# A change to a kernel

A Trainium2 kernel in Tile for eight cores. Each change is traced through the code before it is run; then its result is given, and at the end why.

## The inputs

From the reference program:

~~~python
D_MODEL = 1024
BATCH = 1
SEQ = 256
DEPTH = 1
ATT_HEADS = 8
ATT_HEAD_DIM = 64
ATT_QK_WIDTH = ATT_HEADS * 2 * ATT_HEAD_DIM
ATT_V_WIDTH = ATT_HEADS * 2 * ATT_HEAD_DIM
BLOCK_Q = 128
SSM_WIDTH = 512
SSM_GROUP = 16
SSM_GROUPS = SSM_WIDTH // SSM_GROUP
SSM_STATE = 64
DT_MIN = 0.001
DT_MAX = 0.1
N_BRANCH = 2
IN_WIDTH = 2 * ATT_QK_WIDTH + ATT_V_WIDTH + SSM_WIDTH + N_BRANCH * D_MODEL
N_GROUPS = 4
EXPERTS_PER_GROUP = 8
N_EXPERTS = N_GROUPS * EXPERTS_PER_GROUP
EXPERT_FF = 256
TOP_K_INNER = 2
PLE_DIM = 256
EPS = 1e-6
kernel_name = 'hybrid_s5_diffattn_hiermoe_ple'
~~~

The reference program's inputs, by name, type and shape, before any split over the cores:

~~~text
x: bfloat16 [1, 256, 1024]
p: bfloat16 [1, 1, 256, 256]
attn_norm_g: bfloat16 [1, 1024]
w_in: bfloat16 [1, 1024, 5632]
b_gate: bfloat16 [1, 2048]
q_norm_g: bfloat16 [1, 2, 64]
k_norm_g: bfloat16 [1, 2, 64]
lam_qk: bfloat16 [1, 4, 64]
subln_g: bfloat16 [1, 128]
w_attn_up: bfloat16 [1, 1024, 1024]
ssm_lam_re: bfloat16 [1, 32, 64]
ssm_lam_im: bfloat16 [1, 32, 64]
ssm_log_step: bfloat16 [1, 32]
ssm_b_re: bfloat16 [1, 32, 64, 16]
ssm_b_im: bfloat16 [1, 32, 64, 16]
ssm_c_re: bfloat16 [1, 32, 16, 64]
ssm_c_im: bfloat16 [1, 32, 16, 64]
ssm_d: bfloat16 [1, 32, 16]
w_glu: bfloat16 [1, 512, 512]
b_glu: bfloat16 [1, 512]
w_ssm_up: bfloat16 [1, 512, 1024]
w_out: bfloat16 [1, 1024, 1024]
ffn_norm_g: bfloat16 [1, 1024]
w_router_group: bfloat16 [1, 1024, 4]
b_router_group: bfloat16 [1, 4]
w_router_expert: bfloat16 [1, 4, 1024, 8]
b_router_expert: bfloat16 [1, 4, 8]
w_exp_gate: bfloat16 [1, 4, 8, 1024, 256]
w_exp_up: bfloat16 [1, 4, 8, 1024, 256]
w_exp_down: bfloat16 [1, 4, 8, 256, 1024]
ple_norm_g: bfloat16 [1, 1024]
w_ple_gate: bfloat16 [1, 1024, 1024]
w_ple: bfloat16 [1, 256, 1024]
~~~

## The kernel

This version passes the check below. Parts that the changes do not touch are left out, as marked.

~~~python
import math
from concourse import mybir, bass
from concourse.masks import make_identity
BF = mybir.dt.bfloat16
F16 = mybir.dt.float16
F32 = mybir.dt.float32
I32 = mybir.dt.int32
ACT = mybir.ActivationFunctionType
OP = mybir.AluOpType
AX = mybir.AxisListType.X
GROUPS = [list(range(8))]
EPS = 1e-6
TWO_PI = 6.283185
MAGIC = 12582912.0
def input_shard_spec():
    ab = ("core_a", "core_b")
    abh = ("core_a", "core_b", "hbm")
    spec = {
        "w_attn_up": (None, abh, None),
        "w_exp_gate": (None, ab, "hbm", None, None),
        "w_exp_up": (None, ab, "hbm", None, None),
        "w_exp_down": (None, ab, "hbm", None, None),
# ... lines 23 to 32 left out
def kernel(tc, ins, outs):
    nc = tc.nc
    with (
        tc.manual_schedule(engines={mybir.EngineType.PE, mybir.EngineType.DVE, mybir.EngineType.Activation, mybir.EngineType.SP, mybir.EngineType.Pool}),
        tc.sbuf_pool(name="sb", bufs=1) as sb,
        tc.sbuf_pool(name="wk", bufs=1) as wk,
        tc.psum_pool(name="ps", bufs=1) as pp,
    ):
        _body(tc, nc, ins, outs, sb, wk, pp)
def _body(tc, nc, ins, outs, sb, wk, pp):
    V, S, G, T = nc.vector, nc.scalar, nc.gpsimd, nc.tensor
    def t(name, shape, dt=F32):
        return sb.tile(shape, dt, name=name)
    def tsh(name, tag, shape, dt=F32):
        return sb.tile(shape, dt, name=name, tag=tag)
    def ps(name, tag, shape, dt=F32):
        return pp.tile(shape, dt, name=name, tag=tag)
    SYNC = mybir.DependencyInfo(mybir.DependencyClass.Sync, mybir.DependencyReason.DATA)
    ORDER = mybir.DependencyInfo(mybir.DependencyClass.NoSync, mybir.DependencyReason.DATA)
    def after(inst, prev, info=ORDER):
        tc.add_manual_dep(inst.ins, prev.ins.name, info, reason="order")
    def vec(name):
        return ins[name][:]
    zt_ = t("zt_", [128, 512], BF)
    V.memset(zt_[:], 0.0)
    warm = ps("warm", "f", [128, 512])
    def heat(dst, n):
        for _ in range(n):
            T.matmul(dst, lhsT=zt_[:, 0:128], rhs=zt_[:, 0:dst.shape[-1]], start=True, stop=True, skip_group_check=True)
# ... lines 62 to 69 left out
    rows = t("rows", [10, 128], BF)
# ... lines 71 to 73 left out
    idb = t("idb", [128, 128], BF)
    iot = t("iot", [128, 256])
    mask = t("mask", [128, 384], BF)
# ... lines 77 to 91 left out
    S.dma_start(out=rowsA[:], in_=vec("attn_norm_g")[0].rearrange("(k p) -> k p", p=128))
    S.dma_start(out=lsg[:], in_=vec("ssm_log_step"))
    S.dma_start(out=rowsL[2:4, :], in_=vec("ssm_lam_im")[0].rearrange("(j g) s -> j (g s)", g=2))
    S.dma_start(out=rowsL[0:2, :], in_=vec("ssm_lam_re")[0].rearrange("(j g) s -> j (g s)", g=2))
# ... lines 96 to 100 left out
    lqp = t("lqp", [128, 2, 64])
# ... lines 102 to 115 left out
    def load(dst, src):
        d = nc.sync.dma_start(out=dst, in_=src)
        if len(ring) >= depth[0]:
            after(d, ring[-depth[0]], SYNC)
        ring.append(d)
        if small and (len(ring) % 2 == 0 or 4 <= len(ring) < 9):
            small.pop(0)()
        return d
    def sm_(dst, src):
        return lambda: nc.sync.dma_start(out=dst, in_=src)
# ... lines 126 to 167 left out
    for kh in range(2):
        for e in range(4):
            depth[0] = 2 if kh == 1 and e >= 1 else 3
            for o, nm in ((0, "w_exp_gate"), (256, "w_exp_up")):
                load(wgu[:, e, 4 * kh:4 * kh + 4, o:o + 256], vec(nm)[0, 0, e].rearrange("(k p) f -> p k f", p=128)[:, 4 * kh:4 * kh + 4])
    depth[0] = 3
    def load_wd(e, f):
        return load(wd[:, e, f], vec("w_exp_down")[0, 0, e].rearrange("(k p) f -> p k f", p=128)[:, f])
    for e, f in ((0, 0), (1, 0), (2, 0), (3, 0), (0, 1)):
        load_wd(e, f)
    idh = t("idh", [128, 128], F16)
    V.tensor_copy(out=idh[:], in_=idb[:])
    idf = t("idf", [128, 128])
    V.tensor_copy(out=idf[:], in_=idb[:])
    onesm = t("onesm", [128, 128], BF)
    V.memset(onesm[:], 1.0 / 128.0)
    nhalf = t("nhalf", [128, 2])
    V.memset(nhalf[:], -0.5)
    one = t("one", [128, 1])
# ... lines 187 to 194 left out
    KS = (0, 1, 2, 7, 6, 5, 3, 4)
    LS = (7, 6, 0, 1, 2, 5, 3, 4)
# ... lines 197 to 200 left out
    lre, lim = colL[:, 0:2], colL[:, 2:4]
    xA = ps("xA", "AA", [128, 2, 1024], BF)
    xD = ps("xD", "d", [128, 512], BF)
    xE = ps("xE", "e", [128, 512], BF)
    xb = [xA[:, 0, 0:512], xA[:, 1, 0:512], xD[:], xE[:]]
    def xT(k):
        return xb[k // 2][:, 256 * (k % 2):256 * (k % 2) + 256]
# ... lines 208 to 227 left out
    X = t("X", [128, 2, 2])
    Y = t("Y", [128, 2, 2])
# ... lines 230 to 237 left out
    buh = t("buh", [128, 2, 2, 256], F16)
    sin_, cos_ = snh[:, 0], snh[:, 1]
    pr = tsh("pr", "sh0", [128, 4, 2, 256], F16)
    wgp = tsh("wgp", "sh4", [128, 4, 4, 128], BF)
    sel = t("sel", [128, 2, 32], BF)
    upt = t("upt", [128, 2, 128], BF)
    def hi_a(k):
        S.activation(hi[:, k], xT(k), ACT.Copy, scale=ga[:, k:k + 1])
    def hi_v(k):
        V.tensor_scalar(out=hi[:, k], in0=xT(k), scalar1=ga[:, k:k + 1], scalar2=None, op0=OP.mult)
    def lo_v(k):
        V.scalar_tensor_tensor(out=lo[:, k], in0=xT(k), scalar=ga[:, k:k + 1], in1=hi[:, k], op0=OP.mult, op1=OP.subtract)
    def bc2(ap):
        return ap.unsqueeze(1).to_broadcast([128, 2, 2])
    T.transpose(cA_ps[:, 0:8], rowsA[:], idb[0:8, 0:8])
    V.tensor_copy(out=ga[:], in_=cA_ps[:, 0:8])
    for k in range(8):
        T.transpose(xT(k)[:, 0:128], x[:, 0, 128 * k:128 * k + 128], idb[:])
    for k in range(8):
        T.transpose(xT(k)[:, 128:256], x[:, 1, 128 * k:128 * k + 128], idb[:])
    T.transpose(cA_ps[:, 8:12], rowsL[:], idb[0:4, 0:4])
    for g in range(2):
        T.matmul(lsp[:], lhsT=s2[:, g], rhs=lsg[:].rearrange("o (j g) -> o g j", g=2)[:, g], start=(g == 0), stop=(g == 1), skip_group_check=True)
    pj = [ps("pj0", "B0", [128, 512]), ps("pj1", "B1", [128, 512])]
    uT_ps = ps("uT_ps", "c", [64, 256])
    heat(pj[0][:], 4)
    S.activation(xs[:, 0], x[:, 0], ACT.Square, accum_out=ms[:, 0:1])
    V.scalar_tensor_tensor(out=xs[:, 1], in0=x[:, 1], scalar=1.0, in1=x[:, 1], op0=OP.mult, op1=OP.mult, accum_out=ms[:, 1:2])
    V.tensor_copy(out=colL[:], in_=cA_ps[:, 8:12])
    hi_a(0)
    S.activation(dt[:], lsp[:], ACT.Exp)
    hi_a(1)
    V.tensor_scalar(out=msn[:], in0=ms[:], scalar1=1.0 / 1024.0, scalar2=EPS, op0=OP.mult, op1=OP.add)
    V.tensor_mul(den[:], lre, lre)
    V.tensor_mul(d2[:], lim, lim)
    V.tensor_mul(mag[:], lre, dt[:])
    S.activation(mag[:], mag[:], ACT.Exp)
    V.scalar_tensor_tensor(out=fq[:], in0=lim, scalar=1.0 / (2.0 * math.pi), in1=dt[:], op0=OP.mult, op1=OP.mult)
    V.tensor_add(den[:], den[:], d2[:])
    V.tensor_scalar(out=fr[:], in0=fq[:], scalar1=MAGIC, scalar2=-MAGIC, op0=OP.add, op1=OP.add)
    V.reciprocal(out=den[:], in_=den[:])
    V.tensor_sub(fq[:], fq[:], fr[:])
    V.tensor_mul(lrd[:], lre, den[:])
    V.tensor_tensor(out=p1[:], in0=q25[:], in1=fq[:].unsqueeze(1).to_broadcast([128, 2, 2]), op=OP.add)
    V.tensor_mul(lid[:], lim, den[:])
    V.tensor_scalar(out=p2[:], in0=p1[:], scalar1=MAGIC, scalar2=-MAGIC, op0=OP.add, op1=OP.add)
    V.tensor_scalar_mul(epq[:], msn[:], EPS)
    V.tensor_sub(p1[:], p1[:], p2[:])
# ... lines 286 to 293 left out
    for i in range(2):
        for j in range(2):
            G.tensor_scalar(out=ph[:, i, j], in0=iot[:], scalar1=fq[:, j:j + 1], scalar2=0.25 * i, op0=OP.mult, op1=OP.add)
    G.memset(mkb[:], 1.0)
    G.affine_select(out=mkb[:], in_=mkb[:], pattern=mkp_b, compare_op=OP.is_ge, fill=0.0, base=0, channel_multiplier=1)
    G.affine_select(out=mkb[:], in_=mkb[:], pattern=[[-a, n] for a, n in mkp_b], compare_op=OP.is_ge, fill=0.0, base=63, channel_multiplier=-1)
    for k in KS:
        T.matmul(uT_ps[:], lhsT=w1[:, k, 384:448], rhs=hi[:, k], start=(k == KS[0]), stop=(k == KS[-1]), skip_group_check=True)
        if k == 2:
            rb_ps = ps("rb_ps", "f", [128, 256])
            for tt in range(2):
                T.matmul(rb_ps[:, 128 * tt:128 * tt + 128], lhsT=rstd[:, tt:tt + 1].to_broadcast([128, 128]), rhs=idf[:], start=True, stop=True)
    bT_ps = ps("bT_ps", "f", [64, 2, 2, 128], F16)
    def qk_pass(src, ks, first, last):
        for k in ks:
            for tt in range(2):
                T.matmul(pj[tt][:, 0:256], lhsT=src[:, k, 128 * tt:128 * tt + 128], rhs=w1[:, k, 0:256], start=(k == first), stop=(k == last), skip_group_check=True)
    S.copy(rb[:], rb_ps[:])
    lo_v(7)
    V.tensor_tensor(out=mc[:], in0=sn1[:], in1=bc2(mag[:]), op=OP.mult)
    lo_v(6)
    V.tensor_scalar_add(mc[:, 1], mc[:, 1], -1.0)
    V.tensor_scalar(out=tmp[:, 0], in0=ph[:, 0], scalar1=MAGIC, scalar2=-MAGIC, op0=OP.add, op1=OP.add)
    V.tensor_tensor(out=X[:], in0=mc[:], in1=bc2(lrd[:]), op=OP.mult)
    V.tensor_tensor(out=Y[:], in0=mc[:], in1=bc2(lid[:]), op=OP.mult)
    V.tensor_scalar(out=tmp[:, 1], in0=ph[:, 1], scalar1=MAGIC, scalar2=-MAGIC, op0=OP.add, op1=OP.add)
    V.tensor_add(cf[:, 0], X[:, 1], Y[:, 0])
    V.tensor_sub(cf[:, 1], X[:, 0], Y[:, 1])
    lo_v(0)
    for j in range(2):
        V.tensor_scalar(out=T1[:, :, j], in0=braw[:, :, j], scalar1=cf[:, 0, j:j + 1], scalar2=None, op0=OP.mult)
        V.tensor_scalar(out=T2[:, :, j], in0=braw[:, :, j], scalar1=cf[:, 1, j:j + 1], scalar2=None, op0=OP.mult)
    V.tensor_sub(bs[:, 0], T1[:, 0], T2[:, 1])
    V.tensor_add(bs[:, 1], T1[:, 1], T2[:, 0])
    for i in range(2):
        V.tensor_tensor(out=bw[:, i].rearrange("p j (g h) -> p j g h", h=16), in0=mkb[:], in1=bs[:, i].unsqueeze(2).to_broadcast([128, 2, 4, 16]), op=OP.mult)
    V.tensor_tensor(out=uT[:], in0=uT_ps[:], in1=rb[0:64], op=OP.mult)
    for k in LS[3:]:
# ... lines 332 to 341 left out
    for i, tg in ((0, "c"), (1, "f")):
        bu = ps("bu%d" % i, tg, [128, 2, 256])
        for j in range(2):
            T.matmul(bu[:, j], lhsT=bT[:, i, j], rhs=uT[:], start=True, stop=True, skip_group_check=True)
        S.activation(snh[:, i], ph[:, i], ACT.Sin, scale=TWO_PI)
        S.copy(buh[:, i], bu[:])
    qk_pass(lo, LS[3:], None, LS[-1])
    vu = ps("vu", "e", [128, 2, 128])
    for tt in range(2):
        for k in range(8):
            T.matmul(vu[:, tt], lhsT=hi[:, k, 128 * tt:128 * tt + 128], rhs=w1[:, k, 256:384], start=(k == 0), stop=(k == 7), skip_group_check=True)
    G.memset(mask[:], 0.0)
    for c0 in (0, 256):
        G.affine_select(out=mask[:, c0:c0 + 128], in_=mask[:, c0:c0 + 128], pattern=[[-1, 128]], compare_op=OP.is_ge, fill=-1e30, base=0, channel_multiplier=1)
    G.memset(on32[:], 1.0)
    G.memset(mkc[:], 1.0)
    G.affine_select(out=mkc[:], in_=mkc[:], pattern=mkp_c, compare_op=OP.is_ge, fill=0.0, base=0, channel_multiplier=1)
    G.affine_select(out=mkc[:], in_=mkc[:], pattern=[[-a, n] for a, n in mkp_c], compare_op=OP.is_ge, fill=0.0, base=15, channel_multiplier=-1)
    for i in range(2):
        G.tensor_tensor(out=cw[:, i], in0=mkc[:], in1=craw[:, i].unsqueeze(1).to_broadcast([64, 4, 64]), op=OP.mult)
    G.tensor_mul(pr[:, 3], buh[:, 0], sin_)
    c_ps = ps("c_ps", "c", [128, 4], BF)
    T.transpose(c_ps[:], rowq[:], idb[0:4, 0:4])
    qk2 = tsh("qk2", "sh6", [128, 2, 256])
    ssq = t("ssq", [128, 2, 4])
    rq = t("rq", [128, 2, 4])
    qkn = tsh("qkn", "sh5", [128, 2, 256])
    v = t("v", [128, 2, 128], F16)
    qT = tsh("qT", "sh12", [128, 256])
    kT = t("kT", [128, 256])
    colq = t("colq", [128, 4])
    qkg = t("qkg", [128, 1])
    sub8 = t("sub8", [128, 1])
    dg = t("dg", [64, 64], F16)
    cT = t("cT", [128, 3, 2, 64], F16)
    wri = t("wri", [128, 2, 2, 256], F16)
    zr = t("zr", [128, 2, 2, 256], F16)
    pq = tsh("pq", "sh1", [128, 4, 2, 256], F16)
    def scan(i, j):
        V.tensor_tensor_scan(out=zr[:, i, j], data0=mag[:, j:j + 1].to_broadcast([128, 256]), data1=wri[:, i, j], initial=0.0, op0=OP.mult, op1=OP.add)
    def g64(ap):
        return ap.rearrange("p (g d) -> p g d", d=64)
    for tt in range(2):
        S.activation(qk2[:, tt], pj[tt][:, 0:256], ACT.Square)
    S.preload_act_table_set("natural_log_exp_and_others")
    sc = ps("sc", "AA", [128, 2, 512])
    for m in range(2):
        T.matmul(sc[:, m, 0:384], lhsT=idb[:], rhs=mask[:], start=True, stop=False, skip_group_check=True)
    for tt in range(2):
        V.reduce_sum(out=ssq[:, tt], in_=g64(qk2[:, tt]), axis=AX)
    V.scalar_tensor_tensor(out=ssq[:], in0=ssq[:], scalar=1.0 / 64.0, in1=epq[:].unsqueeze(2).to_broadcast([128, 2, 4]), op0=OP.mult, op1=OP.add)
    S.activation(rq[:], ssq[:], ACT.Ln)
    S.activation(rq[:], rq[:], ACT.Exp, scale=-0.5)
    for tt in range(2):
        S.activation(v[:, tt], vu[:, tt], ACT.Copy, scale=rstd[:, tt:tt + 1])
    lq4 = lqb[:].rearrange("p (a b d) -> p a b d", a=2, b=2)
    G.tensor_mul(lqp[:], lq4[:, :, 0], lq4[:, :, 1])
    G.memset(sel[:], 0.0)
    for tt in range(2):
        G.tensor_copy(out=sel[:, tt, 16 * tt:16 * tt + 16], in_=idb[:, bass.ds(pid * 16, 16)])
    G.memset(upt[:], 1.0)
    G.affine_select(out=upt[:, 0], in_=upt[:, 0], pattern=[[1, 128]], compare_op=OP.is_gt, fill=0.0, base=0, channel_multiplier=-1)
    for q in range(4):
        G.tensor_copy(out=wgp[:, q], in_=wglu[:, q].rearrange("p (c o) -> p o c", o=4))
    V.tensor_mul(pr[:, 0], buh[:, 0], cos_)
    V.tensor_mul(pr[:, 1], buh[:, 1], sin_)
    V.tensor_add(wri[:, 0], pr[:, 0], pr[:, 1])
    V.tensor_mul(pr[:, 2], buh[:, 1], cos_)
    V.tensor_copy(out=colq[:], in_=c_ps[:])
    V.tensor_scalar(out=qkg[:], in0=colq[:, 0:1], scalar1=0.125, scalar2=colq[:, 1:2], op0=OP.mult, op1=OP.mult)
    cT_ps = ps("cT_ps", "c", [128, 2, 2, 64], F16)
    for i in range(2):
        for j in range(2):
            T.transpose(cT_ps[:, i, j], cw[:, i, 2 * j:2 * j + 2].rearrange("p g s -> p (g s)"), idh[0:64, 0:64])
    qkT = [ps("qkT0", "f", [128, 2, 128]), ps("qkT1", "d", [128, 2, 128])]
    for tt in range(2):
        V.tensor_tensor(out=g64(qkn[:, tt]), in0=g64(pj[tt][:, 0:256]), in1=rq[:, tt].unsqueeze(2).to_broadcast([128, 4, 64]), op=OP.mult)
        for a in range(2):
            T.transpose(qkT[tt][:, a], qkn[:, tt, 128 * a:128 * a + 128], idf[:])
    scan(0, 0)
    V.tensor_sub(wri[:, 1], pr[:, 2], pr[:, 3])
    for b in range(2):
        V.tensor_scalar_mul(qT[:, 128 * b:128 * b + 128], qkT[b][:, 0], qkg[:])
        S.copy(kT[:, 128 * b:128 * b + 128], qkT[b][:, 1])
        for m in range(2):
            r = slice(64 * m, 64 * m + 64)
            if b == 0:
                T.matmul(sc[:, m, 0:128], lhsT=qT[r, 0:128], rhs=kT[r, 0:128], start=False, stop=False, skip_group_check=True)
            else:
                T.matmul(sc[:, m, 128:384], lhsT=qT[r, 128:256], rhs=kT[r, 0:256], start=False, stop=True, skip_group_check=True)
    V.tensor_copy(out=cT[:, 0].rearrange("p j (q c) -> p j q c", q=4), in_=cT_ps[:, 0].rearrange("p j (c q) -> p j q c", q=4))
    for i in range(2):
        V.tensor_scalar_mul(cT[:, 1 + i].rearrange("p j (q c) -> p j q c", q=4), cT_ps[:, i].rearrange("p j (c q) -> p j q c", q=4), -1.0)
    nmx = t("nmx", [128, 2, 2])
    sm = t("sm", [128, 2, 2])
    rs = t("rs", [128, 2, 2])
    pe = t("pe", [128, 2, 384])
    wa = tsh("wa", "sh13", [128, 384])
    wb = t("wb", [128, 384], F16)
    wTs = t("wTs", [128, 3, 128], F16)
    osq = t("osq", [128, 256], BF)
    orn = t("orn", [128, 256])
    ot = t("ot", [128, 256], F16)
    lqs = t("lqs", [128, 2])
    lqe = t("lqe", [128, 2])
    nlam = t("nlam", [128, 1])
    cc_ = (slice(0, 128), slice(128, 384))
    def perm(ap):
        return ap.rearrange("p (s t q) -> p t s q", s=8, t=2)
    def nat(ap):
        return ap.rearrange("p (t s q) -> p t s q", s=8, t=2)
    def mx_(b):
        V.tensor_reduce(out=nmx[:, b], in_=sc[:, :, cc_[b]], axis=AX, op=OP.max, negate=True)
        for m in (1, 0):
            S.activation(pe[:, m, cc_[b]], sc[:, m, cc_[b]], ACT.Exp, bias=nmx[:, b, m:m + 1], accum_out=sm[:, b, m:m + 1])
    def comb(b):
        c = cc_[b]
        V.reciprocal(out=rs[:, b], in_=sm[:, b])
        V.tensor_scalar(out=wa[:, c], in0=pe[:, 1, c], scalar1=rs[:, b, 1:2], scalar2=nlam[:], op0=OP.mult, op1=OP.mult)
        V.scalar_tensor_tensor(out=wb[:, c], in0=pe[:, 0, c], scalar=rs[:, b, 0:1], in1=wa[:, c], op0=OP.mult, op1=OP.add)
    def tr(b):
        wTp = ps("wT%d" % b, "fd"[b], [128, 2, 128], F16)
        for n in range(b + 1):
            i = b + n
            T.transpose(wTp[:, n], wb[:, 128 * i:128 * i + 128], idh[:])
        V.tensor_copy(out=wTs[:, b:2 * b + 1], in_=wTp[:, 0:b + 1])
    def att(b):
        for n in range(b + 1):
            T.matmul(om[b][:, 0:128], lhsT=v[:, n], rhs=wTs[:, b + n], start=(n == 0), stop=(n == b), skip_group_check=True)
        tk = slice(128 * b, 128 * b + 128)
        S.activation(osq[:, tk], om[b][:, 0:128], ACT.Square)
        T.matmul(om[b][:, 128:256], lhsT=onesm[:], rhs=osq[:, tk], start=True, stop=True, skip_group_check=True)
        S.activation(orn[:, tk], om[b][:, 128:256], ACT.Ln, bias=epsc[:])
        S.activation(orn[:, tk], orn[:, tk], ACT.Exp, scale=-0.5)
    def fin_o(b):
        tk = slice(128 * b, 128 * b + 128)
        V.scalar_tensor_tensor(out=ot[:, tk], in0=om[b][:, 0:128], scalar=sub8[:], in1=orn[:, tk], op0=OP.mult, op1=OP.mult)
    scan(0, 1)
    scan(1, 0)
    mx_(0)
    V.reduce_sum(out=lqs[:], in_=lqp[:], axis=AX)
    S.activation(lqe[:], lqs[:], ACT.Exp)
    mx_(1)
    V.scalar_tensor_tensor(out=nlam[:], in0=lqe[:, 1:2], scalar=-0.2, in1=lqe[:, 0:1], op0=OP.add, op1=OP.subtract)
    V.tensor_scalar_mul(sub8[:], colq[:, 2:3], 0.8)
    V.tensor_scalar_mul(dg[:].rearrange("p (q c) -> p q c", q=4), idb[0:64, 0:64].rearrange("p (c q) -> p q c", q=4), colq[0:64, 3:4])
    gps = ps("gps", "e", [128, 2, 256])
    for g in range(2):
        for k in range(8):
            T.matmul(gps[:, g], lhsT=wgt[:, k, 128 * g:128 * g + 128], rhs=hi[:, k], start=(k == 0), stop=(k == 7), skip_group_check=True)
    c2_ps = ps("c2_ps", "d", [128, 10], BF)
    T.transpose(c2_ps[:], rows[:], idb[0:10, 0:10])
    om = [ps("om0", "B0", [128, 256]), ps("om1", "B1", [128, 256])]
    scan(1, 1)
    G.tensor_mul(pq[:, 1], zr[:, 1], sin_)
    cols = t("cols", [128, 10])
    V.tensor_copy(out=cols[:, 0:8], in_=c2_ps[:, 0:8])
    V.tensor_scalar_mul(cols[:, 8:10], c2_ps[:, 8:10], 0.5)
    gp = cols[:, 0:8]
    comb(0)
    V.tensor_mul(pq[:, 0], zr[:, 0], cos_)
    tr(0)
    att(0)
    y_ps = ps("y_ps", "c", [64, 256])
    T.matmul(y_ps[:], lhsT=dg[:], rhs=uT[:], start=True, stop=False)
    for j in range(2):
        T.matmul(y_ps[:], lhsT=cT[:, 0, j], rhs=pq[:, 0, j], start=False, stop=False)
    comb(1)
    V.tensor_mul(pq[:, 2], zr[:, 0], sin_)
    tr(1)
    V.tensor_mul(pq[:, 3], zr[:, 1], cos_)
    att(1)
    gx = tsh("gx", "sh7", [128, 2, 256])
    gt = t("gt", [128, 2, 256], F16)
    V.tensor_tensor(out=gx[:], in0=gps[:], in1=rb[:].unsqueeze(1).to_broadcast([128, 2, 256]), op=OP.mult)
    S.preload_act_table_set("gelu_apprx_tanh_and_others")
    for n_, (i, ci) in enumerate(((1, 1), (2, 2), (3, 2))):
        for j in range(2):
            T.matmul(y_ps[:], lhsT=cT[:, ci, j], rhs=pq[:, i, j], start=False, stop=(n_ == 2 and j == 1))
    fin_o(0)
    fin_o(1)
    pya = tsh("pya", "sh3", [128, 2, 1024], F16)
    zt = t("zt", [64, 256], F16)
    S.activation(perm(zt[:]), nat(y_ps[:]), ACT.Gelu_apprx_tanh)
    for g in range(2):
        S.activation(perm(gt[:, g]), nat(gx[:, g]), ACT.Tanh, scale=0.5, bias=cols[:, 8 + g:9 + g])
    for n in range(2):
        for tt in range(2):
            yp = ps("yp%d%d" % (n, tt), ("f", "d", "B0", "B1")[2 * n + tt], [128, 512])
            T.matmul(yp[:], lhsT=ot[:, 128 * tt:128 * tt + 128], rhs=wau[:, 512 * n:512 * n + 512], start=True, stop=True)
            o = pya[:, tt, 512 * n:512 * n + 512]
            if tt == 0:
                V.tensor_copy(out=o, in_=yp[:])
            else:
                S.copy(o, yp[:])
    for a in range(-3, 4):
        if a >= 0:
            V.tensor_add(e4[:, 32 * a:128], e4[:, 32 * a:128], idf[:, 0:128 - 32 * a])
        else:
            V.tensor_add(e4[:, 0:128 + 32 * a], e4[:, 0:128 + 32 * a], idf[:, -32 * a:128])
    zg = t("zg", [128, 4, 32], F16)
    gg = t("gg", [128, 2, 8, 32], F16)
    pgo = tsh("pgo", "sh2", [128, 8, 256], F16)
    with tc.collective(replica_groups=GROUPS, shared_outs=[zg[:], gg[:], pgo[:]], sems=3, stream="z") as cc:
        zi = cc.remote_dma_broadcast_einops(zg[:], zt[:], remote_sem=cc.sems[0], rearrange="R (q c) (S t) -> S (R c) q t", sizes=dict(q=4))
        gi = cc.remote_dma_broadcast_einops(gg[:], gt[:], remote_sem=cc.sems[1], rearrange="R p g (S t) -> S p g R t")
        oi = 0
        for j in range(4):
            oi += cc.remote_dma_broadcast_einops(pgo[32 * j:32 * j + 32], pya[:, :, 256 * j:256 * j + 256], remote_sem=cc.sems[2], rearrange="R (S p) tt c -> S (tt p) R c")
        cc.wait_inc(cc.sems[0], zi, acquire=[zg[:]])
        cc.wait_inc(cc.sems[1], gi, acquire=[gg[:]])
        cc.wait_inc(cc.sems[2], oi, acquire=[pgo[:]])
    G.dma_start(out=wrg, in_=vec("w_router_group")[0].rearrange("(j m h) n -> m j (h n)", j=4, h=2))
    for n in range(4):
        G.dma_start(out=wre[n], in_=vec("w_router_expert")[0, n].rearrange("(j m h) e -> m j (h e)", j=4, h=2))
    G.tensor_copy(out=wr[:, :, 0:4], in_=wrs[:, 0:32].rearrange("p (k n) -> p k n", n=4))
    for n in range(4):
        G.tensor_copy(out=wr[:, :, 4 + 8 * n:12 + 8 * n], in_=wrs[:, 32 + 64 * n:96 + 64 * n].rearrange("p (k n) -> p k n", n=8))
    pr_ = t("pr_", [128, 2, 1024], BF)
    G.memset(pr_[:], 0.0)
    x2_ps = ps("x2_ps", "B0", [128, 256])
    for tt in range(2):
        for j in range(4):
            T.matmul(x2_ps[32 * j:32 * j + 32, :], lhsT=sel[:, tt], rhs=x[:, tt, 256 * j:256 * j + 256], start=(tt == 0), stop=False, tile_position=(0, 32 * j), skip_group_check=True)
    mx = t("mx", [128, 256], F16)
    gl_ps = ps("gl_ps", "d", [128, 4, 32])
    bgo = bgr[:].rearrange("o (c q) -> o q c", q=4)
    for qo in range(4):
        T.matmul(gl_ps[:, qo], lhsT=bgo[:, qo], rhs=on32[:], start=True, stop=False, skip_group_check=True)
        for q in range(4):
            T.matmul(gl_ps[:, qo], lhsT=wgp[:, q, qo], rhs=zg[:, q], start=False, stop=(q == 3), skip_group_check=True)
    ge = t("ge", [128, 4, 32])
    S.activation(ge[:], gl_ps[:], ACT.Tanh, scale=0.5)
    S.preload_act_table_set("natural_log_exp_and_others")
    z2 = t("z2", [128, 4, 32], F16)
    V.scalar_tensor_tensor(out=z2[:], in0=ge[:], scalar=1.0, in1=zg[:], op0=OP.add, op1=OP.mult)
    hp = ps("hp", "c", [128, 512])
    heat(hp[:], 3)
    ys_ps = ps("ys_ps", "c", [128, 256])
    for q in range(4):
        for j in range(4):
            T.matmul(ys_ps[32 * j:32 * j + 32, :], lhsT=z2[:, q], rhs=wsu[:, q, 256 * j:256 * j + 256], start=(q == 0), stop=(q == 3), tile_position=(0, 32 * j), skip_group_check=True)
    gT = ps("gT", "AA", [128, 2, 256], F16)
    for g in range(2):
        for h in range(2):
            T.transpose(gT[:, g, 128 * h:128 * h + 128], gg[:, h, 4 * g:4 * g + 4].rearrange("p j t -> p (j t)"), idh[:])
    gs = t("gs", [128, 2, 256], F16)
    V.tensor_scalar(out=gs[:], in0=gT[:], scalar1=0.5, scalar2=0.5, op0=OP.mult, op1=OP.add)
    t1 = tsh("t1", "sh10", [128, 256], F16)
    V.scalar_tensor_tensor(out=t1[:], in0=ys_ps[:], scalar=0.5, in1=gs[:, 1], op0=OP.mult, op1=OP.mult)
# ... lines 592 to 595 left out
    V.tensor_tensor(out=t2[:], in0=ya[:], in1=gs[:, 0], op=OP.mult)
    hq0 = ps("hq0", "AA", [128, 512])
    heat(hq0[:], 2)
    V.tensor_add(mx[:], t2[:], t1[:])
    def to_cols(src, tag, nm, post):
        tp = ps(nm + "_ps", tag, [128, 2, 128], F16)
        for h in range(2):
            T.transpose(tp[:, h], src[:, 128 * h:128 * h + 128], idh[:])
        o = t(nm, [128, 2, 128], F16)
        hq = ps("hq", "AA", [128, 512])
        heat(hq[:], 2)
        post(o, tp)
        return o
    mT = to_cols(mx, "d", "mT", lambda o, tp: V.tensor_copy(out=o[:], in_=tp[:]))
    def proj(dst, src, w):
        for kk in range(8):
            jj, h = kk // 2, kk % 2
            for j in range(4):
                T.matmul(dst[32 * j:32 * j + 32, :], lhsT=src[:, h, 32 * jj:32 * jj + 32], rhs=w[:, kk, 256 * j:256 * j + 256], start=False, stop=(kk == 7), tile_position=(0, 32 * j), skip_group_check=True)
    proj(x2_ps, mT, wout)
    def row_rms(xps, nm, tag):
        sq = wk.tile([128, 256], F32, name="rsq")
        ss = t(nm + "ss", [128, 1])
        S.activation(sq[:], xps, ACT.Square, accum_out=ss[:])
        sp = ps(nm + "sp", tag, [128, 1])
        T.matmul(sp[:], lhsT=e4[:], rhs=ss[:], start=True, stop=True)
        r = t(nm + "r", [128, 1])
        S.activation(r[:], sp[:], ACT.Ln, scale=1.0 / 1024.0, bias=epsc[:])
        return r, S.activation(r[:], r[:], ACT.Exp, scale=-0.5)
    def gain_evac(gains):
        def f(o, tp):
            V.tensor_tensor(out=o[:].rearrange("p h (j t) -> p h j t", j=4), in0=tp[:].rearrange("p h (j t) -> p h j t", j=4), in1=gains.rearrange("p (j h) -> p h j", h=2).unsqueeze(3).to_broadcast([128, 2, 4, 32]), op=OP.mult)
        return f
    xh = t("xh", [128, 256], F16)
# ... lines 630 to 636 left out
    V.tensor_copy(out=hT[:], in_=hT_ps[:])
# ... lines 638 to 644 left out
    L = t("L", [32, 36])
    V.scalar_tensor_tensor(out=L[:], in0=lg_ps[:], scalar=r2[0:32], in1=brb[:], op0=OP.mult, op1=OP.add)
    V.tensor_scalar_mul(hn[:], xh[:], r2[:])
    hf = tsh("hf", "sh4", [128, 2, 1024], F16)
    ng = t("ng", [32, 1])
    V.tensor_reduce(out=ng[:], in_=L[:, 0:4], axis=AX, op=OP.max, negate=True)
    eg = t("eg", [32, 4])
    sg = t("sg", [32, 1])
    S.activation(eg[:], L[:, 0:4], ACT.Exp, bias=ng[:], accum_out=sg[:])
    pen = t("pen", [32, 4])
    V.tensor_scalar(out=pen[:], in0=L[:, 0:4], scalar1=ng[:], scalar2=0.0, op0=OP.add, op1=OP.is_lt)
    Lm = t("Lm", [32, 4, 8])
    V.scalar_tensor_tensor(out=Lm[:], in0=pen[:].unsqueeze(2).to_broadcast([32, 4, 8]), scalar=-1e30, in1=L[:, 4:36].rearrange("p (n e) -> p n e", e=8), op0=OP.mult, op1=OP.add)
    Lf = Lm[:].rearrange("p n e -> p (n e)")
    m8 = t("m8", [32, 8])
    V.max(m8[:], Lf)
    nm1 = t("nm1", [32, 1])
    V.tensor_scalar_mul(nm1[:], m8[:, 0:1], -1.0)
    ex = t("ex", [32, 32])
    ex_i = S.activation(ex[:], Lf, ACT.Exp, bias=nm1[:])
    tl2 = S.preload_act_table_set("silu_and_others")
    es = t("es", [32, 32])
    den2 = t("den2", [32, 1])
    V.scalar_tensor_tensor(out=es[:], in0=Lf, scalar=m8[:, 1:2], in1=ex[:], op0=OP.is_ge, op1=OP.mult, accum_out=den2[:])
    V.tensor_mul(den2[:], den2[:], sg[:])
    V.reciprocal(out=den2[:], in_=den2[:])
    we = t("we", [32, 32], F16)
    V.tensor_scalar_mul(we[:], es[:], den2[:])
    wf = t("wf", [128, 2, 4], F16)
    with tc.collective(replica_groups=GROUPS, shared_outs=[hf[:], wf[:]], sems=2, stream="h") as cc:
        hi_ = 0
        for j in range(4):
            hi_ += cc.remote_dma_broadcast_einops(hf[:, :, 256 * j:256 * j + 256], hn[32 * j:32 * j + 32], remote_sem=cc.sems[0], repeat="R (tt p) c -> S (R p) tt c", sizes=dict(tt=2))
        wi = cc.remote_dma_broadcast_einops(wf[:], we[:], remote_sem=cc.sems[1], rearrange="R (tt p) (S e) -> S (R p) tt e", sizes=dict(tt=2))
        cc.wait_inc(cc.sems[1], wi, acquire=[wf[:]])
        cc.wait_inc(cc.sems[0], hi_, acquire=[hf[:]])
    rk_w = ps("rk_w", "c", [128, 512])
    se = t("se", [128, 2, 4], BF)
    sei = V.tensor_single_scalar(se[:], wf[:], 0.0, op=OP.is_gt)
    psb = t("psb", [128, 2, 256], BF)
    after(load_wd(1, 1), sei, SYNC)
    load_wd(2, 1)
    load_wd(3, 1)
    after(load(psb[:], vec("p")[0, 0].rearrange("(t p) d -> p t d", p=128)), sei, SYNC)
    wple = tsh("wple", "sh8", [128, 2, 1024], BF)
    wv = vec("w_ple")[0].rearrange("(k p) f -> p k f", p=128)
    for k in range(2):
        load(wple[:, k], wv[:, k])
    wv = vec("w_ple_gate")[0].rearrange("(k p) f -> p k f", p=128)
    wpg_v = wv
    for k in range(5):
        load(wpg[:, k], wpg_v[:, k])
    heat(rk_w[:], 17)
    rk_ps = ps("rk_ps", "c", [128, 2, 4])
    T.matmul(rk_ps[:], lhsT=upt[:, 0], rhs=se[:], start=True, stop=False, skip_group_check=True)
    T.matmul(rk_ps[:, 1], lhsT=upt[:, 1], rhs=se[:, 0], start=False, stop=True, skip_group_check=True)
    ct_ps = ps("ct_ps", "AA", [1, 4])
    for tt in range(2):
        T.matmul(ct_ps[:], lhsT=upt[:, 1, 0:1], rhs=se[:, tt], start=(tt == 0), stop=(tt == 1))
    xw = ps("xw", "d", [128, 512])
    heat(xw[:], 3)
    rk = t("rk", [128, 2, 4])
    V.scalar_tensor_tensor(out=rk[:], in0=rk_ps[:], scalar=1.0, in1=se[:], op0=OP.add, op1=OP.mult)
    P = t("P", [128, 8, 32], F16)
    V.tensor_tensor(out=P[:], in0=rk[:].rearrange("p t e -> p (t e)").unsqueeze(2).to_broadcast([128, 8, 32]), in1=iot[:, 1:33].unsqueeze(1).to_broadcast([128, 8, 32]), op=OP.is_equal)
    top = t("top", [1, 1])
    V.tensor_reduce(out=top[:], in_=ct_ps[:], axis=AX, op=OP.max)
    PW = t("PW", [128, 8, 32], F16)
    V.tensor_tensor(out=PW[:], in0=P[:], in1=wf[:].rearrange("p t e -> p (t e)").unsqueeze(2).to_broadcast([128, 8, 32]), op=OP.mult)
    over = t("over", [1, 7])
    nr = t("nr", [1, 1])
    V.tensor_scalar(out=over[:], in0=iot[0:1, 32:256:32], scalar1=top[:], scalar2=0.0, op0=OP.is_lt, op1=OP.add, accum_out=nr[:])
    nri = t("nri", [1, 1], I32)
    V.tensor_copy(out=nri[:], in_=nr[:])
    Pf = P[:].rearrange("p (t e) s -> p t (e s)", t=2)
    PWf = PW[:].rearrange("p (t e) s -> p t (e s)", t=2)
    xg = tsh("xg", "sh5", [128, 8, 128], F16)
    xgt = [ps("xg%d" % i, tg, [128, 256]) for i, tg in enumerate(("e", "f", "B0", "B1"))]
    xgb = [a[:] for a in xgt]
    for k in range(8):
        for tt in range(2):
            T.matmul(xgb[k // 2][:, 128 * (k % 2):128 * (k % 2) + 128], lhsT=hf[:, tt, 128 * k:128 * k + 128], rhs=Pf[:, tt], start=(tt == 0), stop=(tt == 1), skip_group_check=True)
        if k % 2:
            o = xg[:, k - 1:k + 1].rearrange("p a b -> p (a b)")
            if k % 4 == 1:
                V.tensor_copy(out=o, in_=xgb[k // 2])
            else:
                S.copy(o, xgb[k // 2])
    pT_ps = ps("pT_ps", "d", [128, 2, 128], F16)
    for tt in range(2):
        T.transpose(pT_ps[:, tt], PWf[:, tt], idh[:])
    pT = t("pT", [128, 2, 128], F16)
    V.tensor_copy(out=pT[:], in_=pT_ps[:])
    hgu = ps("hgu", "c", [128, 512])
    for k in range(8):
        for e in range(4):
            T.matmul(hgu[32 * e:32 * e + 32, :], lhsT=xg[:, k, 32 * e:32 * e + 32], rhs=wgu[:, e, k], start=(k == 0), stop=(k == 7), tile_position=(0, 32 * e), skip_group_check=True)
    sg_ = tsh("sg_", "sh12", [128, 256])
    act = t("act", [128, 256], BF)
# ... lines 744 to 747 left out
    with tc.If(rounds > 0):
        with tc.For_i(0, rounds, 1):
            V.tensor_scalar_add(rk[:], rk[:], -32.0)
            V.tensor_tensor(out=P[:], in0=rk[:].rearrange("p t e -> p (t e)").unsqueeze(2).to_broadcast([128, 8, 32]), in1=iot[:, 1:33].unsqueeze(1).to_broadcast([128, 8, 32]), op=OP.is_equal)
            V.tensor_tensor(out=PW[:], in0=P[:], in1=wf[:].rearrange("p t e -> p (t e)").unsqueeze(2).to_broadcast([128, 8, 32]), op=OP.mult)
            for k in range(8):
                g_ps = ps("g_ps", "ef"[k % 2], [128, 128])
# ... lines 755 to 760 left out
            V.tensor_copy(out=pTr[:], in_=q_ps[:])
            u_ps = ps("u_ps", "AA", [128, 512])
            for k in range(8):
                for e in range(4):
                    T.matmul(u_ps[32 * e:32 * e + 32, :], lhsT=xg[:, k, 32 * e:32 * e + 32], rhs=wgu[:, e, k], start=(k == 0), stop=(k == 7), tile_position=(0, 32 * e), skip_group_check=True)
            S.activation(sg_[:], u_ps[:, 0:256], ACT.Silu)
            V.tensor_tensor(out=act[:], in0=u_ps[:, 256:512], in1=sg_[:], op=OP.mult)
            a_ps = ps("a_ps", "f", [128, 2, 128], BF)
            for f in range(2):
                T.transpose(a_ps[:, f], act[:, 128 * f:128 * f + 128], idb[:])
            V.tensor_copy(out=aT[:], in_=a_ps[:])
            for n in range(2):
                y_n = ps("y_n", ("B0", "B1")[n], [128, 512])
                for f in range(2):
                    for e in range(4):
                        T.matmul(y_n[32 * e:32 * e + 32, :], lhsT=aT[:, f, 32 * e:32 * e + 32], rhs=wd[:, e, f, 512 * n:512 * n + 512], start=(f == 0), stop=(f == 1), tile_position=(0, 32 * e), skip_group_check=True)
                V.tensor_copy(out=yb[:, n], in_=y_n[:])
                for tt in range(2):
                    c_n = ps("c_n", "ed"[tt], [128, 512])
                    T.matmul(c_n[:], lhsT=pTr[:, tt], rhs=yb[:, n], start=True, stop=True)
                    pmv = pr_[:, tt, 512 * n:512 * n + 512]
                    V.tensor_tensor(out=pmv, in0=c_n[:], in1=pmv, op=OP.add)
    sl = S.activation(sg_[:], hgu[:, 0:256], ACT.Silu)
    tl3 = S.preload_act_table_set("sigmoid_and_others")
    cb_ = {}
    for n in range(2):
        for tt in range(2):
            cb_[n, tt] = ps("cb%d%d" % (n, tt), ("e", "f", "AA", "d")[2 * n + tt], [128, 512])
    def carry(n, tt):
        T.matmul(cb_[n, tt][:], lhsT=idb[:], rhs=pr_[:, tt, 512 * n:512 * n + 512], start=True, stop=False, skip_group_check=True)
    carry(0, 0)
    carry(0, 1)
    V.tensor_tensor(out=act[:], in0=hgu[:, 256:512], in1=sg_[:], op=OP.mult)
    aT_ps = ps("aT_ps", "c", [128, 2, 128], BF)
    for f in range(2):
        T.transpose(aT_ps[:, f], act[:, 128 * f:128 * f + 128], idb[:])
    V.tensor_copy(out=aT[:], in_=aT_ps[:])
    carry(1, 0)
    carry(1, 1)
    yd = [ps("yd0", "B0", [128, 512]), ps("yd1", "B1", [128, 512])]
    for n in range(2):
        for f in range(2):
            for e in range(4):
                T.matmul(yd[n][32 * e:32 * e + 32, :], lhsT=aT[:, f, 32 * e:32 * e + 32], rhs=wd[:, e, f, 512 * n:512 * n + 512], start=(f == 0), stop=(f == 1), tile_position=(0, 32 * e), skip_group_check=True)
    V.tensor_copy(out=yb[:, 0], in_=yd[0][:])
    S.copy(yb[:, 1], yd[1][:])
    pm = tsh("pm", "sh2", [128, 2, 1024], BF)
    for n in range(2):
        for tt in range(2):
            T.matmul(cb_[n, tt][:], lhsT=pT[:, tt], rhs=yb[:, n], start=False, stop=True, skip_group_check=True)
            if tt == 0:
                pmi = V.tensor_copy(out=pm[:, tt, 512 * n:512 * n + 512], in_=cb_[n, tt][:])
            else:
                S.copy(pm[:, tt, 512 * n:512 * n + 512], cb_[n, tt][:])
    after(load(wpg[:, 5], wpg_v[:, 5]), pmi, SYNC)
    load(wpg[:, 6], wpg_v[:, 6])
    load(wpg[:, 7], wpg_v[:, 7])
    po_ps = ps("po_ps", "B1", [128, 2, 32])
    for k in range(2):
        for tt in range(2):
            T.matmul(po_ps[:, k], lhsT=psb[:, tt, 128 * k:128 * k + 128], rhs=sel[:, tt], start=(tt == 0), stop=(tt == 1), skip_group_check=True)
    po = t("po", [128, 2, 32], BF)
    V.tensor_copy(out=po[:], in_=po_ps[:])
    pw_ps = ps("pw_ps", "c", [128, 256])
    for k in range(2):
        for j in range(4):
            T.matmul(pw_ps[32 * j:32 * j + 32, :], lhsT=po[:, k], rhs=wple[:, k, 256 * j:256 * j + 256], start=(k == 0), stop=(k == 1), tile_position=(0, 32 * j), skip_group_check=True)
    pw = tsh("pw", "sh10", [128, 256], F16)
    V.tensor_copy(out=pw[:], in_=pw_ps[:])
    x3_ps = ps("x3_ps", "B0", [128, 256])
    T.matmul(x3_ps[:], lhsT=idf[:], rhs=x2[:], start=True, stop=False)
    pg = tsh("pg", "sh3", [128, 8, 256], BF)
    with tc.collective(replica_groups=GROUPS, shared_outs=[pg[:]], sems=1, stream="m") as cc:
# ... lines 834 to 837 left out
    hp3 = ps("hp3", "e", [128, 512])
    heat(hp3[:], 4)
    for r in range(8):
        T.matmul(x3_ps[:], lhsT=idb[:], rhs=pg[:, r], start=False, stop=(r == 7))
    x3h = t("x3h", [128, 256], F16)
    V.tensor_copy(out=x3h[:], in_=x3_ps[:])
    sq3 = wk.tile([128, 256], F32, name="rsq")
    ss3 = t("ss3", [128, 1])
    S.activation(sq3[:], x3h[:], ACT.Square, accum_out=ss3[:])
    hp4 = ps("hp4", "AA", [128, 512])
    heat(hp4[:], 2)
    tp = ps("h3T_ps", "f", [128, 2, 128], F16)
    for h in range(2):
        T.transpose(tp[:, h], x3h[:, 128 * h:128 * h + 128], idh[:])
    heat(hp4[:], 1)
    sp3 = ps("sp3", "d", [128, 1])
    T.matmul(sp3[:], lhsT=e4[:], rhs=ss3[:], start=True, stop=True)
# ... lines 855 to 857 left out
    gain_evac(gp)(h3T, tp)
    V.tensor_scalar(out=m3[:], in0=sp3[:], scalar1=1.0 / 1024.0, scalar2=EPS, op0=OP.mult, op1=OP.add)
    G.tensor_tensor(out=r3[:], in0=m3[:], in1=nhalf[:, 0:1], op=OP.pow)
    gate_ps = ps("gate_ps", "c", [128, 256])
    for kk in range(8):
        jj, h = kk // 2, kk % 2
        for j in range(4):
            T.matmul(gate_ps[32 * j:32 * j + 32, :], lhsT=h3T[:, h, 32 * jj:32 * jj + 32], rhs=wpg[:, kk, 256 * j:256 * j + 256], start=(kk == 0), stop=(kk == 7), tile_position=(0, 32 * j), skip_group_check=True)
    eg3 = tsh("eg3", "sh11", [128, 256], F16)
    sg3 = S.activation(eg3[:], gate_ps[:], ACT.Sigmoid, scale=r3[:])
# ... lines 868 to 882 left out
    S.dma_start(out=ov[:, :, 512:1024], in_=fin[:, :, 512:1024])
~~~

## The check

Each version is built for the chip and then run in the instruction-level simulator with its race detector on. The run must end, and the outputs must be finite and agree with the reference within bounds. A version can fail by a data race, a semaphore race, a deadlock, NaN or inf, wrong values, a read of memory that it has not written, or a refusal by the build. The simulator fills memory that was never written with NaN and refuses most reads of bytes that still belong to an earlier tile. Tile gives a tile its slot at its first write; tiles of one tag take their slots in the order in which the code first writes them, while other ready work may be reordered; a deadlock over slots is found when the kernel is built. The race detector takes semaphore waits and drains, with what follows from them, as order. Queue order serves between TensorE's matmuls and transposes, except in the row-tile case below; on another engine it does not order a compute instruction's write after an earlier compute instruction's read, whatever the distance. It also counts as data races, when nothing orders them, two engines on one PSUM bank and 32-partition quadrant, reads included; two matmuls from different row tiles of one tiling mode into one bank and quadrant; and two Pool instructions in which different Q7 cores both read or both write the same 16 partitions, the cores being counted from each operand's start partition. A wait on an engine's compute instruction covers its earlier compute instructions. Most reads of SBUF or PSUM bytes last written under another tensor's name are refused, padding included.

## Change 1, to the kernel above

~~~diff
--- before.py
+++ after.py
@@ -384,9 +384,10 @@
     for tt in range(2):
         S.activation(qk2[:, tt], pj[tt][:, 0:256], ACT.Square)
     S.preload_act_table_set("natural_log_exp_and_others")
-    sc = ps("sc", "AA", [128, 2, 512])
-    for m in range(2):
-        T.matmul(sc[:, m, 0:384], lhsT=idb[:], rhs=mask[:], start=True, stop=False, skip_group_check=True)
+    sc1 = ps("sc1", "AA", [128, 2, 256])
+    T.matmul(sc1[:], lhsT=idb[:], rhs=mask[:, 128:384].unsqueeze(1).to_broadcast([128, 2, 256]), start=True, stop=False, skip_group_check=True)
+    hx = ps("hx", "f", [128, 512])
+    heat(hx[:], 3)
     for tt in range(2):
         V.reduce_sum(out=ssq[:, tt], in_=g64(qk2[:, tt]), axis=AX)
     V.scalar_tensor_tensor(out=ssq[:], in0=ssq[:], scalar=1.0 / 64.0, in1=epq[:].unsqueeze(2).to_broadcast([128, 2, 4]), op0=OP.mult, op1=OP.add)
@@ -418,7 +419,8 @@
         V.tensor_tensor(out=g64(qkn[:, tt]), in0=g64(pj[tt][:, 0:256]), in1=rq[:, tt].unsqueeze(2).to_broadcast([128, 4, 64]), op=OP.mult)
         for a in range(2):
             T.transpose(qkT[tt][:, a], qkn[:, tt, 128 * a:128 * a + 128], idf[:])
-    scan(0, 0)
+    sc0 = ps("sc0", "B0", [128, 2, 128])
+    T.matmul(sc0[:], lhsT=idb[:], rhs=mask[:, 0:128].unsqueeze(1).to_broadcast([128, 2, 128]), start=True, stop=False, skip_group_check=True)
     V.tensor_sub(wri[:, 1], pr[:, 2], pr[:, 3])
     for b in range(2):
         V.tensor_scalar_mul(qT[:, 128 * b:128 * b + 128], qkT[b][:, 0], qkg[:])
@@ -426,9 +428,10 @@
         for m in range(2):
             r = slice(64 * m, 64 * m + 64)
             if b == 0:
-                T.matmul(sc[:, m, 0:128], lhsT=qT[r, 0:128], rhs=kT[r, 0:128], start=False, stop=False, skip_group_check=True)
+                T.matmul(sc0[:, m], lhsT=qT[r, 0:128], rhs=kT[r, 0:128], start=False, stop=(m == 1), skip_group_check=True)
             else:
-                T.matmul(sc[:, m, 128:384], lhsT=qT[r, 128:256], rhs=kT[r, 0:256], start=False, stop=True, skip_group_check=True)
+                T.matmul(sc1[:, m], lhsT=qT[r, 128:256], rhs=kT[r, 0:256], start=False, stop=(m == 1), skip_group_check=True)
+    scan(0, 0)
     V.tensor_copy(out=cT[:, 0].rearrange("p j (q c) -> p j q c", q=4), in_=cT_ps[:, 0].rearrange("p j (c q) -> p j q c", q=4))
     for i in range(2):
         V.tensor_scalar_mul(cT[:, 1 + i].rearrange("p j (q c) -> p j q c", q=4), cT_ps[:, i].rearrange("p j (c q) -> p j q c", q=4), -1.0)
@@ -451,9 +454,10 @@
     def nat(ap):
         return ap.rearrange("p (t s q) -> p t s q", s=8, t=2)
     def mx_(b):
-        V.tensor_reduce(out=nmx[:, b], in_=sc[:, :, cc_[b]], axis=AX, op=OP.max, negate=True)
+        scb = (sc0, sc1)[b]
+        V.tensor_reduce(out=nmx[:, b], in_=scb[:], axis=AX, op=OP.max, negate=True)
         for m in (1, 0):
-            S.activation(pe[:, m, cc_[b]], sc[:, m, cc_[b]], ACT.Exp, bias=nmx[:, b, m:m + 1], accum_out=sm[:, b, m:m + 1])
+            S.activation(pe[:, m, cc_[b]], scb[:, m], ACT.Exp, bias=nmx[:, b, m:m + 1], accum_out=sm[:, b, m:m + 1])
     def comb(b):
         c = cc_[b]
         V.reciprocal(out=rs[:, b], in_=sm[:, b])
@@ -476,46 +480,46 @@
     def fin_o(b):
         tk = slice(128 * b, 128 * b + 128)
         V.scalar_tensor_tensor(out=ot[:, tk], in0=om[b][:, 0:128], scalar=sub8[:], in1=orn[:, tk], op0=OP.mult, op1=OP.mult)
-    scan(0, 1)
-    scan(1, 0)
-    mx_(0)
-    V.reduce_sum(out=lqs[:], in_=lqp[:], axis=AX)
-    S.activation(lqe[:], lqs[:], ACT.Exp)
-    mx_(1)
-    V.scalar_tensor_tensor(out=nlam[:], in0=lqe[:, 1:2], scalar=-0.2, in1=lqe[:, 0:1], op0=OP.add, op1=OP.subtract)
-    V.tensor_scalar_mul(sub8[:], colq[:, 2:3], 0.8)
-    V.tensor_scalar_mul(dg[:].rearrange("p (q c) -> p q c", q=4), idb[0:64, 0:64].rearrange("p (c q) -> p q c", q=4), colq[0:64, 3:4])
+    c2_ps = ps("c2_ps", "c", [128, 10], BF)
+    T.transpose(c2_ps[:], rows[:], idb[0:10, 0:10])
     gps = ps("gps", "e", [128, 2, 256])
     for g in range(2):
         for k in range(8):
             T.matmul(gps[:, g], lhsT=wgt[:, k, 128 * g:128 * g + 128], rhs=hi[:, k], start=(k == 0), stop=(k == 7), skip_group_check=True)
-    c2_ps = ps("c2_ps", "d", [128, 10], BF)
-    T.transpose(c2_ps[:], rows[:], idb[0:10, 0:10])
+    V.reduce_sum(out=lqs[:], in_=lqp[:], axis=AX)
+    S.activation(lqe[:], lqs[:], ACT.Exp)
+    scan(0, 1)
+    V.scalar_tensor_tensor(out=nlam[:], in0=lqe[:, 1:2], scalar=-0.2, in1=lqe[:, 0:1], op0=OP.add, op1=OP.subtract)
+    V.tensor_scalar_mul(sub8[:], colq[:, 2:3], 0.8)
+    V.tensor_scalar_mul(dg[:].rearrange("p (q c) -> p q c", q=4), idb[0:64, 0:64].rearrange("p (c q) -> p q c", q=4), colq[0:64, 3:4])
+    mx_(0)
+    mx_(1)
+    scan(1, 0)
+    comb(0)
+    tr(0)
     om = [ps("om0", "B0", [128, 256]), ps("om1", "B1", [128, 256])]
+    comb(1)
+    att(0)
     scan(1, 1)
     G.tensor_mul(pq[:, 1], zr[:, 1], sin_)
+    tr(1)
+    V.tensor_mul(pq[:, 0], zr[:, 0], cos_)
     cols = t("cols", [128, 10])
     V.tensor_copy(out=cols[:, 0:8], in_=c2_ps[:, 0:8])
     V.tensor_scalar_mul(cols[:, 8:10], c2_ps[:, 8:10], 0.5)
     gp = cols[:, 0:8]
-    comb(0)
-    V.tensor_mul(pq[:, 0], zr[:, 0], cos_)
-    tr(0)
-    att(0)
     y_ps = ps("y_ps", "c", [64, 256])
     T.matmul(y_ps[:], lhsT=dg[:], rhs=uT[:], start=True, stop=False)
     for j in range(2):
         T.matmul(y_ps[:], lhsT=cT[:, 0, j], rhs=pq[:, 0, j], start=False, stop=False)
-    comb(1)
+    att(1)
     V.tensor_mul(pq[:, 2], zr[:, 0], sin_)
-    tr(1)
     V.tensor_mul(pq[:, 3], zr[:, 1], cos_)
-    att(1)
     gx = tsh("gx", "sh7", [128, 2, 256])
     gt = t("gt", [128, 2, 256], F16)
     V.tensor_tensor(out=gx[:], in0=gps[:], in1=rb[:].unsqueeze(1).to_broadcast([128, 2, 256]), op=OP.mult)
     S.preload_act_table_set("gelu_apprx_tanh_and_others")
-    for n_, (i, ci) in enumerate(((1, 1), (2, 2), (3, 2))):
+    for n_, (i, ci) in enumerate(((2, 2), (3, 2), (1, 1))):
         for j in range(2):
             T.matmul(y_ps[:], lhsT=cT[:, ci, j], rhs=pq[:, i, j], start=False, stop=(n_ == 2 and j == 1))
     fin_o(0)
@@ -694,7 +698,7 @@
     wpg_v = wv
     for k in range(5):
         load(wpg[:, k], wpg_v[:, k])
-    heat(rk_w[:], 17)
+    heat(rk_w[:], 13)
     rk_ps = ps("rk_ps", "c", [128, 2, 4])
     T.matmul(rk_ps[:], lhsT=upt[:, 0], rhs=se[:], start=True, stop=False, skip_group_check=True)
     T.matmul(rk_ps[:, 1], lhsT=upt[:, 1], rhs=se[:, 0], start=False, stop=True, skip_group_check=True)
~~~

### Trace

1. The diff, hunk by hunk.
   - Hunk 1: `sc` (tag "AA", [128, 2, 512] F32) becomes `sc1` ([128, 2, 256]), seeded by one broadcast-mask matmul. `hx` on tag "f" takes three heat matmuls.
   - Hunk 2: `scan(0, 0)` moves later. `sc0` ([128, 2, 128], tag "B0") is seeded from `mask[:, 0:128]`.
   - Hunk 3: the score matmuls write `sc0[:, m]` and `sc1[:, m]`, with `stop=(m == 1)`.
   - Hunk 4: `mx_` reads `scb`.
   - Hunk 5: `c2_ps` moves from tag "d" to "c"; scans, combs, transposes and atts are reordered; the last `y_ps` products are permuted.
   - Hunk 6: heat on `rk_w` goes from 17 to 13.

2. Hunk 1, operands of the seed. `sc1` is 2 x 256 x 4 = 2048 bytes per partition, exactly one bank. The output has 512 columns, the permitted maximum. The moving operand is `mask[:, 128:384]` with a zero-step middle dimension, a plain free-dimension pattern on 128 partitions, bf16 like `idb`. `mask` is written over all 384 columns by `G.memset(mask[:], 0.0)` and then patched by `affine_select` at 0 and 256, earlier in the code. Columns 128:384 therefore hold 128 zeros followed by a causal block, which is what query block 1 needs against keys 0 to 255. The values are right.

3. Hunk 1, `hx`. Tag "f" runs `bu1`, `hx`, `qkT0`, `wT0`. `hx` can start once `S.copy(buh[:, 1], bu[:])` has finished with `bu1`, and that copy depends on nothing later. `hx` is written from `zt_`, which is memset, and is never read. No cycle arises, and no stale read either.

4. Hunk 2, the slot for `sc0`. Tag "B0" runs `pj0`, `sc0`, `om0`. The readers of `pj0` are the Square and the `qkn` multiply for tt = 0. Both stand before the seed and need only `rq`. The seed matmul has `start=True` over 256 columns, so it writes all of `sc0`. `om0` is first written in `att(0)`, after `comb(0)`, which consumes the exponentials that read `sc0`. The slot order is acyclic.

5. Hunk 3, the layout by hand. In the old tile, `sc[:, m, ...]` started at byte 2048 * m: m = 0 in the first bank of "AA", m = 1 in the second. In the new ones, `sc0[:, 0]` covers bytes 0 to 511 and `sc0[:, 1]` bytes 512 to 1023 of the same bank. `sc1[:, 0]` covers bytes 0 to 1023 and `sc1[:, 1]` bytes 1024 to 2047 of one bank.

6. Hunk 3, the row positions. The operands are `qT[r, 0:128]` and `kT[r, 0:128]` with `r = slice(64 * m, 64 * m + 64)`. For m = 0 the contraction uses partitions 0 to 63; for m = 1 it uses 64 to 127. The Trainium skill's TensorE page says the row tile follows the start partition of the SBUF operands. The two matmuls are therefore 64-row tiles at rows 0 and 64 of one tiling mode. Both outputs cover partitions 0 to 127, so all four quadrants are shared.

7. Is anything ordering these two? For b = 0 the instructions are `T.matmul(sc0[:, 0], ...)` then `T.matmul(sc0[:, 1], ...)`, adjacent on TensorE. The second waits on the same `qT` multiply and `kT` copy as the first, and reads nothing that the first writes. No printed line adds a semaphore from the first to the second; there is no `after` here. The skill's PSUM page says different row tiles may not access one bank at the same time and that software must synchronise them. Queue order does not serve across row tiles in the check, and disjoint columns do not help, since the rule is per bank and quadrant. Tile leaves two TensorE instructions to queue order, so its same-bank tracking between engines adds no wait. The pair is an unordered bank conflict.

8. The same for b = 1: `sc1[:, 0]` from rows 0 to 63 and `sc1[:, 1]` from rows 64 to 127, one bank, adjacent. In the earlier layout the two values of m had separate banks, and within one bank both writes came from the same row tile. The separation that kept it clean has gone.

9. Hunk 3, flags. Each seed's `start=True` sets the bits of every column of its tile, so the following `start=False` matmuls accumulate. The `stop=(m == 1)` change has no effect on the data, since the PSUM page gives `last_mm` no observable effect.

10. Hunk 4. `mx_(0)` has VectorE reduce `sc0`, then ScalarE reads it after `nmx`. `mx_(1)` reduces `sc1` in another bank while ScalarE may still read `sc0`. The shapes [128, 2, 128] and [128, 2, 256] reduce to [128, 2], and each exponential matches `pe[:, m, cc_[b]]`. This is clean.

11. Hunk 5, tags. "c" runs `cT_ps`, `c2_ps`, `y_ps`. The `c2_ps` transpose waits for the three `cT` evacuations on VectorE, which need only the transposes of `cw`. `y_ps` waits for the `cols` copies, which stand before it on VectorE and need only `c2_ps`. On "d", `wT1` follows `qkT1`, read by then. No TensorE instruction waits on a VectorE instruction that waits back on it.

12. Hunk 5, data. `nlam` is written before `comb(0)`; `sub8` before `fin_o`. `scan(0, 0)` and `scan(0, 1)` still precede `pq[:, 0]`, which reads `zr[:, 0]`. `pq[:, 1]` reads `zr[:, 1]` on Pool after `scan(1, 1)`. The `y_ps` permutation keeps the pairs (1,1), (2,2), (3,2), and its stop lands on the last. The sum is unchanged.

13. Hunk 6 only shortens a warm-up write to `rk_w`, which is never read.

14. The finding is the row-tile pair of steps 6 to 8. It needs no particular schedule: no order exists between the m = 0 and m = 1 matmuls, first in `sc0` and then in `sc1`. Nothing else found fails, at build time or earlier in the run. The forecast is a PSUM bank conflict reported as a data race at the `sc0` pair.

Verdict before the run: it fails with a data race (chance of passing: 5 in 100).

### Result

The version failed with a data race.

~~~text
concourse.bass_interp.WorkerRaceCondition: Worker process crashed during simulation: 1 (exit code 1), 2 (exit code 1), 3 (exit code 1), 4 (exit code 1), 5 (exit code 1), 6 (exit code 1), 7 (exit code 1), 8 (exit code 1)
Worker 1 raised bass_rust.PsumBankConflict: PSUM bank conflict (core 0): PE WRITE(sc0_533) and the earlier PE WRITE(sc0_533) both use PSUM bank 6, partitions 0-31, and nothing orders them: the earlier instruction is PE instruction #213 and engine PE is only synchronized with PE instructions through #208. PSUM collision: two Tensor Engine matmuls from different row tiles (stationary operands at SBUF partitions 0 and 64, tiling mode 64x128) write the same PSUM bank quadrant (partitions 0-127 and 0-127) without ordering. The PE array runs different row tiles of one tiling mode concurrently; on tr [cut]
Prior Instruction I-538 :  PE Matmult wait:S[Activation_88]>=22 out=[dt.float32@sc0_533_set:[[256, 128], [1, 128]]] in=[dt.float32@kT_479_set:[[256, 64], [1, 128]], dt.float32@qT_478_set:[[256, 64], [1, 128]]] start_tensor_calc=False stop_tensor_calc=False tile_size=(64, 128) tile_position=(0, 0)  layer=timed_kernel
Current Instruction I-539 :  PE Matmult out=[dt.float32@sc0_533_set+128:[[256, 128], [1, 128]]] in=[dt.float32@kT_479_set+16384:[[256, 64], [1, 128]], dt.float32@qT_478_set+16384:[[256, 64], [1, 128]]] start_tensor_calc=False stop_tensor_calc=True tile_size=(64, 128) tile_position=(64, 0)  update:S[PE_88]+=3 layer=timed_kernel
Prior Instruction Traceback:
File "kernel.py", line 41, in kernel
_body(tc, nc, ins, outs, sb, wk, pp)
File "kernel.py", line 431, in _body
T.matmul(sc0[:, m], lhsT=qT[r, 0:128], rhs=kT[r, 0:128], start=False, stop=(m == 1), skip_group_check=True)
~~~

## Trying a fix

Steps 6 to 8 found this fault. I-538 and I-539, PE writes from 64x128 row tiles at partitions 0 and 64, share sc0_533 in bank 6; PE is synchronized only through #208, before #213. Separate banks per m need no new wait; sc1 has the same slip and gets the same cure.

~~~diff
--- before.py
+++ after.py
@@ -385,6 +385,7 @@
         S.activation(qk2[:, tt], pj[tt][:, 0:256], ACT.Square)
     S.preload_act_table_set("natural_log_exp_and_others")
-    sc1 = ps("sc1", "AA", [128, 2, 256])
-    T.matmul(sc1[:], lhsT=idb[:], rhs=mask[:, 128:384].unsqueeze(1).to_broadcast([128, 2, 256]), start=True, stop=False, skip_group_check=True)
+    sc1 = ps("sc1", "AA", [128, 2, 512])
+    for m in range(2):
+        T.matmul(sc1[:, m, 0:256], lhsT=idb[:], rhs=mask[:, 128:384], start=True, stop=False, skip_group_check=True)
     hx = ps("hx", "f", [128, 512])
     heat(hx[:], 3)
@@ -420,6 +421,7 @@
         for a in range(2):
             T.transpose(qkT[tt][:, a], qkn[:, tt, 128 * a:128 * a + 128], idf[:])
-    sc0 = ps("sc0", "B0", [128, 2, 128])
-    T.matmul(sc0[:], lhsT=idb[:], rhs=mask[:, 0:128].unsqueeze(1).to_broadcast([128, 2, 128]), start=True, stop=False, skip_group_check=True)
+    sc0 = [ps("sc00", "B0", [128, 128]), ps("sc01", "B1", [128, 128])]
+    for m in range(2):
+        T.matmul(sc0[m][:], lhsT=idb[:], rhs=mask[:, 0:128], start=True, stop=False, skip_group_check=True)
     V.tensor_sub(wri[:, 1], pr[:, 2], pr[:, 3])
     for b in range(2):
@@ -429,7 +431,7 @@
             r = slice(64 * m, 64 * m + 64)
             if b == 0:
-                T.matmul(sc0[:, m], lhsT=qT[r, 0:128], rhs=kT[r, 0:128], start=False, stop=(m == 1), skip_group_check=True)
+                T.matmul(sc0[m][:], lhsT=qT[r, 0:128], rhs=kT[r, 0:128], start=False, stop=True, skip_group_check=True)
             else:
-                T.matmul(sc1[:, m], lhsT=qT[r, 128:256], rhs=kT[r, 0:256], start=False, stop=(m == 1), skip_group_check=True)
+                T.matmul(sc1[:, m, 0:256], lhsT=qT[r, 128:256], rhs=kT[r, 0:256], start=False, stop=True, skip_group_check=True)
     scan(0, 0)
     V.tensor_copy(out=cT[:, 0].rearrange("p j (q c) -> p j q c", q=4), in_=cT_ps[:, 0].rearrange("p j (c q) -> p j q c", q=4))
@@ -455,8 +457,8 @@
         return ap.rearrange("p (t s q) -> p t s q", s=8, t=2)
     def mx_(b):
-        scb = (sc0, sc1)[b]
-        V.tensor_reduce(out=nmx[:, b], in_=scb[:], axis=AX, op=OP.max, negate=True)
+        scb = ((sc0[0][:], sc0[1][:]), (sc1[:, 0, 0:256], sc1[:, 1, 0:256]))[b]
         for m in (1, 0):
-            S.activation(pe[:, m, cc_[b]], scb[:, m], ACT.Exp, bias=nmx[:, b, m:m + 1], accum_out=sm[:, b, m:m + 1])
+            V.tensor_reduce(out=nmx[:, b, m:m + 1], in_=scb[m], axis=AX, op=OP.max, negate=True)
+            S.activation(pe[:, m, cc_[b]], scb[m], ACT.Exp, bias=nmx[:, b, m:m + 1], accum_out=sm[:, b, m:m + 1])
     def comb(b):
         c = cc_[b]
~~~

Each bank now receives scores from one row tile only: B0 and B1 for block 0, the two banks of AA for block 1. The new slot chain pj1, sc01, om1 on B1 is acyclic, because the qkn multiply ends pj1 and the exponentials of mx_(0) end sc01 before att(1). No SBUF is added, and AA already spans two banks. The main remaining risk is a second fault in the reordered scans and tags, which the early stop could have hidden. Chance of passing: 88 in 100.

The patched version passed the check.

The run confirms that separate banks clear the reported conflict; the patched version was not run on a chip. The patch cures the fault and adds no wait between the matmuls. It gives up the two broadcast seeds for four matmuls, the packing of `sc0` and `sc1` into one bank each, and the single reduction in `mx_`; for `sc1` one reduction could have stayed. The `sc1` hunk was not tested alone. No other printed place shows the slip.

## Why change 1 failed

The deciding rule, from the Trainium skill's PSUM page, is that different row tiles of one tiling mode need ordering on one bank and quadrant; TensorE queue order does not supply it. In the passing kernel `sc` was [128, 2, 512] in F32, so each `m` had its own 2048-byte bank.

The hazard is real on a chip: the PSUM page measured error 1004 for such writes on trn2 at four or more fp32 columns, and here each has at least 128.

The trace in hindsight. The forecast was right, by the true cause. Steps 5 to 7 decided it; step 8 extends it to `sc1`, which no message reached.

Step 4 is false in "need only `rq`": of the two `pj0` readers named, only the `qkn` multiply reads `rq`; the Square writes `qk2`, from which `rq` is computed. The slot conclusion is unaffected.

Step 11's claims about tags "c" and "d" are borne out for the check: the patched version keeps that reordering and passed. The deciding steps, 5 to 8, do not rest on left-out lines.

To carry over. When matmul outputs are repacked to save PSUM banks, check the start partitions of the SBUF operands: matmuls from different row tiles of one tiling mode, such as 64-row slices at partitions 0 and 64, need a real wait, an explicit drain, or separate banks or quadrants where their outputs would share a bank and a 32-partition quadrant, even when their columns are disjoint.
